# A change to a kernel

A Trainium2 kernel in raw Bass for eight cores. Each change is traced through the code before it is run; then its result is given, and at the end why.

## The inputs

From the reference program:

~~~python
D_MODEL = 2048
BATCH = 2
SEQ = 8192
DEPTH = 1
HEAD_DIM = 128
BLOCK = 128
EPS = 1e-6
DIL_PATTERNS = ((128, 1), (512, 4), (2048, 16))
N_GROUPS = len(DIL_PATTERNS)
A_HEADS_PER_GROUP = 8
A_HEADS = N_GROUPS * A_HEADS_PER_GROUP
A_WIDTH = A_HEADS * HEAD_DIM
A_OUT = A_HEADS_PER_GROUP * HEAD_DIM
B_Q_HEADS = 16
B_KV_HEADS = 2
B_GROUP = B_Q_HEADS // B_KV_HEADS
B_WINDOW = 128
B_Q_WIDTH = B_Q_HEADS * HEAD_DIM
B_KV_WIDTH = B_KV_HEADS * HEAD_DIM
D_FF = 4 * D_MODEL
N_ATTN_HEADS = B_Q_HEADS + A_HEADS
OFF_QA = 0
OFF_KA = OFF_QA + A_WIDTH
OFF_VA = OFF_KA + A_WIDTH
OFF_QB = OFF_VA + A_WIDTH
OFF_KB = OFF_QB + B_Q_WIDTH
OFF_VB = OFF_KB + B_KV_WIDTH
OFF_GA = OFF_VB + B_KV_WIDTH
OFF_GB = OFF_GA + D_MODEL
IN_COLS = OFF_GB + D_MODEL
kernel_name = "hybrid_dilated_swa_sink_gated_block"
def setup_inputs(seed: int = 0) -> dict:
    key = jax.random.key(seed)
    ks = jax.random.split(key, 15)
    f32 = jnp.float32
    def w(k, shape, fan_in):
        return jax.random.normal(k, shape, f32) * (fan_in ** -0.5)
    def gain(k, shape):
        return 1.0 + 0.1 * jax.random.normal(k, shape, f32)
    return {
        "x": jax.random.normal(ks[0], (BATCH, SEQ, D_MODEL), f32),
        "norm1_g": gain(ks[1], (DEPTH, D_MODEL)),
        "w_in": w(ks[2], (DEPTH, D_MODEL, IN_COLS), D_MODEL),
        "q_norm_a": gain(ks[3], (DEPTH, HEAD_DIM)),
        "k_norm_a": gain(ks[4], (DEPTH, HEAD_DIM)),
        "q_norm_b": gain(ks[5], (DEPTH, HEAD_DIM)),
        "k_norm_b": gain(ks[6], (DEPTH, HEAD_DIM)),
        "sinks_b": 0.5 * jax.random.normal(ks[7], (DEPTH, B_Q_HEADS), f32),
        "w_branch_a": w(ks[8], (DEPTH, A_OUT, D_MODEL), A_OUT),
        "w_branch_b": w(ks[9], (DEPTH, B_Q_WIDTH, D_MODEL), B_Q_WIDTH),
        "w_out": w(ks[10], (DEPTH, D_MODEL, D_MODEL), D_MODEL),
        "norm2_g": gain(ks[11], (DEPTH, D_MODEL)),
        "w_ff1": w(ks[12], (DEPTH, D_MODEL, D_FF), D_MODEL),
        "w_ff2": w(ks[13], (DEPTH, D_FF, D_MODEL), D_FF),
    }
~~~

## The kernel

This version passes the check below. Parts that the changes do not touch are left out, as marked.

~~~python
import math
from contextlib import ExitStack
from dataclasses import dataclass
import numpy as np
import ml_dtypes
import concourse.bass as bass
import concourse.mybir as mybir
from concourse.bass_utils import run_bass_kernel_spmd
F32 = mybir.dt.float32
BF16 = mybir.dt.bfloat16
AF = mybir.ActivationFunctionType
ALU = mybir.AluOpType
D = 2048
NCH = 16
TOWN = 2048
TEXT = 4096
DFF = 8192
EPS = 1e-6
NEG = -1.0e9
N_CORES = 8
OFF_QA, OFF_KA, OFF_VA, OFF_QB, OFF_KB, OFF_VB, OFF_GA, OFF_GB = 0, 3072, 6144, 9216, 11264, 11520, 11776, 13824
IN_COLS = 15872
class Grp:
    def __init__(self, name, d, halo, nheads):
        self.name, self.d, self.halo, self.nheads = name, d, halo, nheads
        self.start = TOWN - halo
        self.L = (halo + TOWN) // d
        self.Lq = TOWN // d
        self.nb = self.Lq // 128 + 1
        self.nblk = d * self.nb
        self.ktot = halo + TOWN
# ... lines 32 to 34 left out
GB = Grp("b", 1, 128, 2)
AGRPS = [GA0, GA1, GA2]
def alibi_slopes():
    i = np.arange(1, 41, dtype=np.float32)
    return (2.0 ** (-8.0 * i / 40)).astype(np.float32)
NPIECE = 124
NV = {"a0": 8, "a1": 8, "a2": 8, "b": 2}
STEPS, NG, TAIL, QLEAD = 160, 128, 20, 6
# ... lines 43 to 45 left out
    done = 0
# ... lines 47 to 50 left out
        done = want
# ... lines 52 to 56 left out
    for kind, i in jobs:
# ... lines 58 to 61 left out
    def __init__(self, nc, base, limit):
        self.nc, self.base, self.limit, self.n = nc, base, limit, 0
    def at(self, name, shape, dtype, off):
        nbytes = int(np.prod(shape[1:])) * (4 if dtype == F32 else 2)
        assert off % 32 == 0 and self.base + off + nbytes <= self.limit, (name, off, nbytes)
        self.n += 1
        return self.nc.alloc_sbuf_tensor_at(f"{name}_{self.n}", list(shape), dtype, offset=self.base + off)
def ap_of(t):
    return t if isinstance(t, bass.AP) else t[:]
def custom_ap(base_ap, extra_off, dims):
    a = ap_of(base_ap)
    return bass.AP(a.tensor, a.offset + extra_off, [list(a.ap[0])] + [list(x) for x in dims])
class Q:
    def __init__(self, eng):
        self.eng, self.seen = eng, {}
    def wait_ge(self, sem, value):
        if self.seen.get(sem.name, 0) < value:
            self.seen[sem.name] = value
            self.eng.wait_ge(sem, value)
# ... lines 81 to 103 left out
    def __init__(self, n, limits):
        self.free, self.usable, self.limits = list(range(n)), set(range(n)), limits
        self.of, self.use, self.next = {}, {}, 0
        self.total = [0] * 16
# ... lines 108 to 121 left out
NOST = 6
# ... lines 123 to 126 left out
        self.done = {}
# ... lines 128 to 143 left out
    def add(self, kind, **kw):
        it = Item(kind, **kw)
        self.order.append(it)
        return it
    def load(self, upto=NPIECE):
        for p in self.slots.fill(upto):
            s = self.slots.of[p]
            self.add("wload", i=p, stage=s, n=self.slots.use[p], mm=self.slot_done.get(s, ()))
    def release(self, pieces, mm):
        for p, ev in zip(pieces, mm):
            s = self.slots.of[p]
            self.slot_done[s] = ev
            self.slot_last[s] = len(self.order)
            if s in self.slots.usable:
                self.slots.free.append(s)
        self.load()
    def main_bank(self):
        b = self.main % self.ring
        self.main += 1
        return b
    def flush(self):
        while self.pending:
            it = self.pending.pop(0)
            if it.kind == "ep":
                lo, cnt = self.sum_ring
                b = lo + self.nsum % cnt
                self.nsum += 1
                it.sum_bank, it.sum_free = b, self.bank_free[b]
                self.bank_free[b] = ("f_ln", it.n)
            self.order.append(it)
# ... lines 174 to 188 left out
    def proj(self, piece, t0, n, dst, halo_copy=False, **kw):
        self.nf += 1
        b = self.main_bank()
        it = Item("proj", n=self.nf, pieces=(piece,), t0=t0, ncols=n, bank=b, bank_free=self.bank_free[b],
                  job=dst, halo_copy=halo_copy, **kw)
        self.order.append(it)
        self.flush()
        self.add("proj2", job=it)
        self.bank_free[b] = ("f_out", self.nf)
        self.pending.append(Item("ep", n=self.nf, job=it))
# ... lines 199 to 216 left out
    def put_out(self, it, idx):
        s = self.no % NOST
        self.no += 1
        it.stage, it.stage_use, it.pieces = s, self.o_uses[s], (idx,)
        self.o_uses[s] += 1
        self.o_stored[idx].append((s, 16 * self.o_uses[s]))
    def add_pv(self, st):
        g, h, _, is_b, slot, _ = UNITS[st // 4]
        it = self.add("pv", i=st // 4, j=st % 4, n=st)
        if is_b:
            self.put_out(it, slot)
        return [(h, c) for c in range(4)] if g is GA2 and st % 4 == 3 else []
    def add_fin(self, h, c):
        self.put_out(self.add("fin", i=h, j=c), h)
    def build(self):
        self.norm_stage()
        self.key_stage()
        self.attention_stage()
# ... lines 235 to 239 left out
        def va(sl, j):
            nonlocal vb
            self.values(GA2, j, tuple(4 * sl + i for i in range(4)), 512, 512 * sl, vb % 4)
            vb += 1
        def tr(j):
            for half in range(2):
                b = 4 + (2 * j + half) % 4
                self.add("tr", i=j, j=half, bank=b, bank_free=self.bank_free[b])
                self.bank_free[b] = ("x_tc1", j + 1) if half else ("x_tc0", j + 1)
# ... lines 249 to 287 left out
    def v_slab(self, g, pieces, ncols, col0):
        for blk in range(g.nblk):
            r, jb = divmod(blk, g.nb)
            t0 = g.start + g.d * 128 * jb + r
            self.flush()
            self.values(g, blk, pieces, ncols, col0, self.main_bank(), t0, t0 == TOWN - 128)
        self.v_stored[g.name] = list(self.stage_uses)
        self.release(pieces, [("v_mm", self.nv)] * len(pieces))
# ... lines 296 to 343 left out
        def job(kind, i):
            p = piece_of[kind, i // 4]
            if kind == "q":
                self.proj(p, TOWN + 512 * (i % 4), 512, ("q", UNITS[i // 4][0], i // 4, 512 * (i % 4)),
                          first=i % 4 == 0)
                ev = ("f_mm", self.nf)
            else:
                self.gate(i, p)
                ev = ("g_mm", self.ng)
            if last_of[kind, i // 4] == (kind, i):
                self.release((p,), [ev])
        self.add("prep", i=0)
        self.add("prep", i=1)
        for kind, i in plan:
# ... lines 358 to 398 left out
TSLOT = 12
B11, B21, B22, T1, T2, T3, T4 = range(7)
PRODUCT = {"P1": (0, "A11", B11, True), "P2": (0, "A12", B21, False), "P6": (1, "S2", T2, True),
           "P7": (1, "A21", T3, False), "P4": (1, "A22", T4, False), "P5": (2, "S1", T1, True),
           "P3": (2, "S4", B22, False)}
BRANCH = {"a11": (6, "Wa0", 0), "a12": (7, "Wa0", 1), "a21": (6, "Wa1", 0), "a22": (7, "Wa1", 1)}
QUARTER = {"11": (0, 0), "12": (0, 1), "21": (1, 0), "22": (1, 1)}
# ... lines 406 to 418 left out
class Tail:
    def __init__(self, plan):
        self.quads = []
        nd = ne = nu = na = ncb = 0
        for p in range(2):
            stages = [("D", 0), ("E", 0)] + [(k, s) for s in range(4) for k in "UY"]
            for kind, s in stages:
                src = 80 * p + 8 if kind == "U" else len(self.quads) - 8
                for n in range(8):
                    self.quads.append(Quad(len(self.quads), p, kind, n, s, nd, ne, nu, na, ncb, src))
                    nd += kind == "D"
                    ne += kind == "E"
                    nu += kind == "U"
                    na += kind in "EY"
                    ncb += kind in "DEU"
        self.prod, nprod, release = {}, 0, []
# ... lines 435 to 453 left out
        for q in self.quads:
            for name in self.blocks(q) + ["S1", "S2", "S4"]:
                if n < TSLOT:
                    k, ev = first[n], None
                else:
                    i, was, done = freed[n - TSLOT]
                    k, ev = self.slot[i, was], (done, 4 * i + 4)
                self.slot[q.i, name], self.slot_free[q.i, name] = k, ev
                if name[0] != "S":
# ... lines 463 to 465 left out
    def blocks(self, q):
        return ["A21", "A22", "A11", "A12"] + (["Wa0", "Wa1"] if q.kind == "D" else [])
    def products(self, q):
        names = [(q.i, "P1")]
        if q.i and self.quads[q.i - 1].kind != "D":
            names.append((q.i - 1, "P4"))
        if q.kind == "D":
            rest = ["P6", "P5", "a11", "a12", "P7", "P2", "a21", "a22", "P3", "P4"]
        else:
            rest = ["P6", "P5", "P2", "P7", "P3"] + (["P4"] if q.i == 159 else [])
        return names + [(q.i, x) for x in rest]
def area_of(n):
    return (n + 6) % 8
SLOPES = alibi_slopes()
UNITS = []
# ... lines 481 to 485 left out
NU = len(UNITS)
def attn_blocks(g, f):
    if g.d == 1:
        return [(128 * (4 * f + j), 4 * f + j, 4 * f + j + 1, 4 * f + j, 4 * f + j + 1) for j in range(4)]
    if g.d == 4:
        return [(512 * f + 128 * j, 5 * f + j, 5 * f + j + 1, 5 * f + j, 5 * f + j + 1) for j in range(4)]
    return [(128 * r, 2 * r, 2 * r + 1, r, 16 + r) for r in range(4 * f, 4 * f + 4)]
def count_steps(kind_of):
    seen, out = {}, []
    for st in range(STEPS):
        k = kind_of(st)
        seen[k] = seen.get(k, 0) + 1
        out.append((k, seen[k]))
    return out
def step_kind(st):
    g = UNITS[st // 4][0]
    return "b" if g is GB else "a0" if g is GA0 else "a12"
STEP_N = count_steps(step_kind)
OUT_FREE = {"b": "o_b", "a0": "o_a0", "a12": "o_add"}
SUM_FREE = {"b": "r_ln", "a0": "d_copy", "a12": "d_add"}
def build_program():
    nc = bass.Bass("TRN2", target_bir_lowering=False, dynamic_dma_scratch_size=4096)
    def dram(name, shape, dt, kind):
        return nc.dram_tensor(name, list(shape), dt, kind=kind).ap()
# ... lines 510 to 533 left out
    quads = tail.quads
    psum = [nc.alloc_psum_tensor(f"bank{i}", [128, 512], F32) for i in range(8)]
    CB = 4224
# ... lines 537 to 545 left out
    A = Area(nc, CB + 1216, 229344)
    W0, OWN, HAL = 0, 32768, 98304
    RX = HAL + 65536
    VST = RX + 32768
    G1 = VST + 4096
    RTAB = G1 + 8192
# ... lines 552 to 563 left out
    KEYB = {"a0": 4352, "a1": 5120, "a2": 8192, "b": 4352}
# ... lines 565 to 574 left out
    PT = [A.at(f"PT{i}", [128, 1024], BF16, off + 16384 + 2048 * i) for i in range(2)]
# ... lines 576 to 578 left out
    PS = [A.at(f"PS{i}", [128, 512], BF16, (W0 + 31744, off + 20480)[i]) for i in range(2)]
# ... lines 580 to 584 left out
    tw = [A.at(f"tw{i}", [128, 1024], BF16, W0 + 2048 * i) for i in range(TSLOT)]
    s1 = [A.at(f"s1{i}", [128, 512], F32, W0 + 24576 + 2048 * i) for i in range(2)]
    t16 = A.at("t16", [128, 512], F32, W0 + 28672)
    U = A.at("U", [128, 7, 8, 512], BF16, OWN)
    t15 = A.at("t15", [128, 512], F32, OWN + 57344)
    r2b = A.at("r2b", [128, 1024], F32, OWN + 59392)
    x12 = [A.at(f"x12{i}", [128, 512], BF16, OWN + 63488 + 1024 * i) for i in range(2)]
    H = A.at("H", [128, 7, 8, 512], BF16, HAL)
    ACC = HAL + 57344
    acc = [A.at(f"acc{i}", [128, 2, 1024], F32, ACC + 8192 * i) for i in range(8)]
    oA = [A.at(f"oA{p}", [128, 8, 1024], BF16, ACC + (0, 49152)[p]) for p in range(2)]
    gt = [[A.at(f"gt{p}{i}", [128, 2, 2, 1024], F32, ACC + (16384, 0)[p] + 16384 * i) for i in range(2)]
# ... lines 597 to 600 left out
    S = {}
    es = ExitStack()
    def sems(*names):
        for name in names:
            S[name] = es.enter_context(nc.semaphore(name))
    sems("c_id", "c_g1", "c_gvec", "c_sink", "c_g2", "c_rtab")
    for pre, n in (("x_in", 3), ("w_in", TSLOT), ("v_out", 8), ("k_out", 2), ("z_out", 6), ("o_out", NOST), ("o_in", 5),
                   ("gt_in", 2), ("xr_in", 8), ("y_out", 8)):
        sems(*[f"{pre}{i}" for i in range(n)])
    sems(*[f"kin_{g.name}" for g in AGRPS + [GB]], *[f"vin_{g.name}" for g in AGRPS + [GB]])
    sems("ones", "x_sq", "x_ln", "x_rstd", "x_norm", "x_tr", "x_tc0", "x_tc1", "hb", "gvs", "esx")
    sems("v_mm", "v_act", "v_dve", "f_mm", "f_sq", "f_sum", "f_ln", "f_rb", "f_out", "g_mm", "g_act", "g_dve")
    sems("e_c", "e_p", "s_mm", "p_exp", "p_t", "p_s", "pv_mm", "ps_mm", "r_ln", "r_rec", "o_b", "o_a0", "d_copy",
         "o_add", "d_add", "n_ln", "n_rec", "o_fin")
    sems("prod", "wsum", "snap", "t16", "t15", "comb", "ocomb")
    sems("sig", "m_ga", "m_c", "m_gb", "m_add")
    sems("acc_t", "acc11", "acc22", "acc12", "acc21", "h2", "sqe", "sqacc", "hl_hi", "hl_lo", "n2_sum", "n2_ln", "n2_exp")
    sems("uc", "u_relu", "u_act", "u12", "vmul", "rmul")
    def after(e, ev):
        if ev:
            e.wait_ge(S[ev[0]], ev[1])
    def weight(p):
        return w[plan.slots.of[p]]
    def weight_in(e, p):
        e.wait_ge(S[f"w_in{plan.slots.of[p]}"], 16 * plan.slots.use[p])
    def hsl(c, t0, n):
        return hH[:, c, t0:t0 + n] if t0 < TOWN else hO[:, c, t0 - TOWN:t0 - TOWN + n]
    def perm(tile, d, L, u0, n):
        if d == 1:
            return tile[:, u0:u0 + n]
        return custom_ap(tile, u0 // d, [[1, n // d], [L, d]])
    def step_free(st, names, bank):
        if st == 0:
            return plan.attn_free[bank]
        kind, n = STEP_N[st - 1]
        return names[kind], n
    def head_slots(e, idx, stored, sem):
        for s, v in stored[idx]:
            e.wait_ge(S[f"{sem}{s}"], v)
    nquad = len(quads)
    def prod_done(e, i, name):
        e.wait_ge(S["prod"], tail.prod[i, name])
    def slot_ready(e, q, name):
        ev = tail.slot_free[q.i, name]
        k = tail.slot[q.i, name]
        if ev:
            e.wait_ge(S["prod"], ev[0])
            e.wait_ge(S["wsum"], ev[1])
        else:
            after(e, plan.slot_done[k // 2])
            if k in plan.slot_done:
                after(e, plan.slot_done[k])
    def block_in(e, q, name):
        k = tail.slot[q.i, name]
        old = plan.slots.total[k] if k < len(w) else 0
        e.wait_ge(S[f"w_in{k}"], 16 * (old + tail.slot_use[q.i, name]))
    def wblock(q, name):
        return tw[tail.slot[q.i, name]]
    def weight_sum(e, eng, q, x):
        name, a, b, op = (("S1", "A21", "A22", ALU.add), ("S2", "S1", "A11", ALU.subtract),
                          ("A21", "A11", "A21", ALU.subtract), ("S4", "A12", "S2", ALU.subtract))[x]
        for src in (a, b):
            if src[0] == "A":
                block_in(e, q, src)
        e.wait_ge(S["wsum"], 4 * q.i + x)
        if name[0] == "S":
            slot_ready(e, q, name)
        eng.tensor_tensor(out=wblock(q, name)[:], in0=wblock(q, a)[:], in1=wblock(q, b)[:], op=op).then_inc(S["wsum"], 1)
    def head_comb(e, eng, p, x):
        if p:
            prod_done(e, quads[80 * p - 9].i, "P4")
        e.wait_ge(S["ocomb"], 4 * p + x)
        if x == 0:
# ... lines 674 to 684 left out
        eng.tensor_tensor(out=H[:, o, :, :], in0=H[:, a, :, :], in1=H[:, b, :, :],
                          op=ALU.subtract).then_inc(S["ocomb"], 1)
    def operand_in(e, q, op, c):
        if q.kind == "D":
# ... lines 689 to 692 left out
            return
        by = quads[q.src + c]
        if op in (T1, T2, T3, T4):
            e.wait_ge(S["comb"], 4 * by.kc + {T1: 1, T3: 2, T2: 3, T4: 4}[op])
# ... lines 697 to 702 left out
    def operand_free(e, q):
        if q.kind == "D" and q.p == 0:
            e.wait_ge(S["g_mm"], NG)
        else:
            prod_done(e, quads[q.i - q.n - 1].i, "P4")
    def nsqacc(q, x):
        return 30 * q.p + max(0, 4 * q.n + x + 1 - 2)
    def pe_program(eng):
# ... lines 711 to 811 left out
        def bank_ready(q, r):
            b = 3 * (q.i % 2) + r
            if q.i < 2:
                after(e, {4: ("p_exp", 2 * STEPS - 1), 5: ("p_exp", 2 * STEPS)}.get(b, plan.bank_free[b]))
                return
            o = quads[q.i - 2]
            if o.kind == "D":
                e.wait_ge(S[("m_gb", "m_c", "m_c")[r]], (4 * o.kd + 2, 3 * o.kd + 3, 3 * o.kd + 2)[r])
            elif o.kind == "U":
                e.wait_ge(S[("u_relu", "uc", "uc")[r]], 3 * o.ku + (1, 3, 2)[r])
            else:
                e.wait_ge(S[("acc11", "acc21", "acc12")[r]], o.ka + 1)
        def product(q, name):
            r, wname, op, first = PRODUCT[name]
            pb = psum[3 * (q.i % 2) + r]
            if wname in ("A11", "A12", "A22"):
                block_in(e, q, wname)
            else:
                e.wait_ge(S["wsum"], 4 * q.i + {"S1": 1, "S2": 2, "A21": 3, "S4": 4}[wname])
            if first:
                bank_ready(q, r)
            elif name == "P2":
                e.wait_ge(S["snap"], q.i + 1)
            elif name == "P7":
                e.wait_ge(S["t16"], q.i + 1)
            elif name == "P3":
                e.wait_ge(S["t15"], q.i + 1)
            elif q.kind == "D":
                e.wait_ge(S["m_c"], 3 * q.kd + 1)
            elif q.kind == "U":
                e.wait_ge(S["uc"], 3 * q.ku + 1)
            else:
                e.wait_ge(S["acc22"], q.ka + 1)
            src = U if q.kind in "EY" else H
            for c in range(8):
                operand_in(e, q, op, c)
                mm = eng.matmul(psum[3 * (q.i % 2) + r][:, :], lhsT=wblock(q, wname)[:, 128 * c:128 * c + 128],
                                rhs=src[:, op, c, :], start=first and c == 0, stop=c == 7,
                                skip_group_check=not first)
            mm.then_inc(S["prod"], 1)
# ... lines 852 to 880 left out
    def act_program(eng):
# ... lines 882 to 994 left out
        def snapshot(q):
            if q.i >= 2:
# ... lines 997 to 1001 left out
                else:
                    e.wait_ge(S["t16"], o.i + 1)
                    e.wait_ge(S["t15"], o.i + 1)
                    e.wait_ge(S["acc_t"], 3 * o.ka + 3)
            else:
                after(e, plan.slot_done[6])
            prod_done(e, q.i, "P1")
            eng.copy(out=s1[q.i % 2][:], in_=psum[3 * (q.i % 2)][:, :]).then_inc(S["snap"], 1)
        def sigmoids(kd):
            p, n = divmod(kd, 8)
            e.wait_ge(S[f"gt_in{kd % 2}"], 32 * (kd // 2 + 1))
            for j in range(2):
                g = gt[p][kd % 2][:, j, :, :]
                eng.activation(out=g, in_=g, func=AF.Sigmoid).then_inc(S["sig"], 1)
        def second_norm(q, x):
            o, t = QUARTER[x]
            y = ("11", "22", "12", "21").index(x)
            a = acc[area_of(q.n)][:, o, 512 * t:512 * t + 512]
            e.wait_ge(S["acc" + x], q.ka + 1)
            e.wait_ge(S["c_g2"], 16)
            if x == "12":
# ... lines 1023 to 1035 left out
            else:
# ... lines 1037 to 1040 left out
                elif q.p:
                    e.wait_ge(S["u_act"], 96)
                    e.wait_ge(S["vmul"], 32)
                else:
                    for z in range(NOST):
# ... lines 1046 to 1048 left out
        def up(q, x):
            y = ("11", "22", "21").index(x)
            operand_free(e, q)
            if x == "11":
                prod_done(e, q.i, "P2")
                src, dst = psum[3 * (q.i % 2)][:, :], rt[0][:]
                e.wait_ge(S["sqacc"], 30 * (q.p + 1))
                e.wait_ge(S["u_act"], 3 * q.ku)
            else:
                src = dst = t15[:] if x == "22" else s1[q.i % 2][:]
                e.wait_ge(S["uc"], 3 * q.ku + y + 1)
            if q.s == 0 and q.n in (4, 5):
                e.wait_ge(S["n2_sum"], 2 * q.p + 2)
            eng.activation(out=dst, in_=src, func=AF.Relu).then_inc(S["u_relu"], 1)
            e.wait_ge(S["u_relu"], 3 * q.ku + y + 1)
            eng.activation(out=U[:, (B11, B22, B21)[y], q.n, :], in_=dst, func=AF.Square).then_inc(S["u_act"], 1)
        def norm_factors(p):
            for t in range(2):
                r = r2b[:, 512 * t:512 * t + 512]
                e.wait_ge(S["n2_sum"], 2 * p + t + 1)
                eng.activation(out=r, in_=psum[6 + t][:, :], func=AF.Ln, scale=1.0 / D, bias=EPS).then_inc(S["n2_ln"], 1)
            for t in range(2):
                r = r2b[:, 512 * t:512 * t + 512]
                e.wait_ge(S["n2_ln"], 2 * p + t + 1)
                eng.activation(out=vb[t], in_=r, func=AF.Exp).then_inc(S["n2_exp"], 1)
            for t in range(2):
                r = r2b[:, 512 * t:512 * t + 512]
                eng.activation(out=r, in_=r, func=AF.Exp, scale=-1.0).then_inc(S["n2_exp"], 1)
# ... lines 1077 to 1096 left out
    def gate_stage_free(e, job):
        e.wait_ge(S[f"z_out{job.stage}"], 16 * job.stage_use)
        if job.stage_use == 0 and job.stage < 2:
            for s in (2 * job.stage, 2 * job.stage + 1):
                e.wait_ge(S[f"v_out{s}"], 16 * plan.v_total[s])
        elif job.stage_use == 0:
            e.wait_ge(S["f_sum"], plan.nf)
            e.wait_ge(S["f_out"], plan.nf)
    def dve_program(eng):
# ... lines 1106 to 1108 left out
        for it in order:
# ... lines 1110 to 1139 left out
            elif k == "ep":
                job = it.job
                nn, r = job.ncols, rb[(n - 1) % 3][:, 0:job.ncols]
                src = psum[job.bank][:, 0:nn]
                e.wait_ge(S["f_rb"], n)
                if job.job[0] == "k":
# ... lines 1146 to 1159 left out
                if g.d > 1:
                    src = src.rearrange("p (u r) -> p u r", r=g.d)
                    r = r.rearrange("p (u r) -> p u r", r=g.d)
                eng.scalar_tensor_tensor(out=dst, in0=src, scalar=gcol, in1=r, op0=ALU.mult,
                                         op1=ALU.mult).then_inc(S["f_out"], 1)
            elif k == "gate2" and it.job.stage % 2 == 1:
# ... lines 1166 to 1169 left out
            elif k == "scores":
                u, f = it.i, it.j
                g, p, s = UNITS[u][0], n % 2, u % 2
                if g is GA2:
                    e_prev = custom_ap(Ep[s], 0, [[0, 4], [1, 128]])
                elif g.d == 4 or f == 0:
                    e_prev = Ep[s][:]
                else:
# ... lines 1178 to 1229 left out
                    eng.tensor_tensor(out=ov, in0=po, in1=ov, op=ALU.add).then_inc(S["o_add"], 1)
                    e.wait_ge(S["ps_mm"], n + 1)
                    e.wait_ge(S["d_copy"], 4 * (h + 1))
                    e.wait_ge(S["d_add"], nadd)
                    eng.tensor_tensor(out=dv, in0=pd, in1=dv, op=ALU.add).then_inc(S["d_add"], 1)
                    nadd += 1
            elif k == "fin":
                h, c = it.i, it.j
                cs = slice(512 * c, 512 * c + 512)
                e.wait_ge(S["n_rec"], 4 * h + c + 1)
                e.wait_ge(S["o_add"], 8 * (h + 1))
                out_stage_free(e, it)
                eng.tensor_tensor(out=ost[it.stage][:], in0=Oacc[:, cs], in1=Dacc[:, cs],
                                  op=ALU.mult).then_inc(S["o_fin"], 1)
            elif k == "ocomb":
                for x in range(4):
                    head_comb(e, eng, 0, x)
            elif k == "tsum":
                for x in range(4):
                    weight_sum(e, eng, quads[0], x)
        def bank(q, r):
            return psum[3 * (q.i % 2) + r][:, :]
        def kept_sums(q, x):
            e.wait_ge(S["snap"], q.i + 1)
            prod_done(e, q.i, "P6" if x == "t16" else "P5")
            if q.i == 0:
                if x == "t16":
                    for z in range(NOST):
                        e.wait_ge(S[f"o_out{z}"], 16 * plan.o_uses[z])
                else:
                    e.wait_ge(S["g_mm"], NG)
            if x == "t15" and q.i and quads[q.i - 1].kind == "U":
                e.wait_ge(S["u_act"], 3 * quads[q.i - 1].ku + 2)
            eng.tensor_tensor(out=(t16 if x == "t16" else t15)[:], in0=bank(q, 1 if x == "t16" else 2),
                              in1=s1[q.i % 2][:], op=ALU.add).then_inc(S[x], 1)
        def combine(q, x):
            buf = H if q.kind == "E" else U
            n = 4 * q.kc + x
            f = x12[q.kc % 2][:]
            if x == 0:
                if q.kind == "E":
                    e.wait_ge(S["h2"], 4 * q.ke + 3)
                elif q.kind == "U":
                    e.wait_ge(S["u12"], q.ku + 1)
                    e.wait_ge(S["u_act"], 3 * q.ku + 1)
                else:
                    e.wait_ge(S["m_add"], 4 * q.kd + 3)
                operand_free(e, q)
                o, a, b = T1, f, buf[:, B11, q.n, :]
            elif x == 1:
                if q.kind == "U":
                    e.wait_ge(S["u_act"], 3 * q.ku + 2)
                o, a, b = T3, buf[:, B22, q.n, :], f
            elif x == 2:
                e.wait_ge(S["comb"], 4 * q.kc + 1)
                o, a, b = T2, buf[:, B22, q.n, :], buf[:, T1, q.n, :]
            else:
                if q.kind == "E":
                    e.wait_ge(S["h2"], 4 * q.ke + 4)
                elif q.kind == "U":
                    e.wait_ge(S["u_act"], 3 * q.ku + 3)
                    if q.s == 0 and q.n >= 6:
                        e.wait_ge(S["vmul"], 32 * q.p + 16)
                else:
                    e.wait_ge(S["m_add"], 4 * q.kd + 4)
                e.wait_ge(S["comb"], 4 * q.kc + 3)
                o, a, b = T4, buf[:, B21, q.n, :], buf[:, T2, q.n, :]
            eng.tensor_tensor(out=buf[:, o, q.n, :], in0=a, in1=b, op=ALU.subtract).then_inc(S["comb"], 1)
        def next_sum(q, x):
            if q.i + 1 < nquad:
                weight_sum(e, eng, quads[q.i + 1], x)
        def merge_quad(q):
            p, kd = q.p, q.kd
            g = gt[p][kd % 2]
            def gate(j, x):
                o, t = QUARTER[x]
                return g[:, j, o, 512 * t:512 * t + 512]
            def branch_a(x):
                b, _, _ = BRANCH["a" + x]
                prod_done(e, q.i, "a" + x)
                e.wait_ge(S["sig"], 2 * kd + 2)
                eng.tensor_tensor(out=gate(0, x), in0=psum[b][:, :], in1=gate(0, x), op=ALU.mult).then_inc(S["m_ga"], 1)
            def gate_b(x, src):
                e.wait_ge(S["sig"], 2 * kd + 2)
                eng.tensor_tensor(out=gate(1, x), in0=src, in1=gate(1, x), op=ALU.mult).then_inc(S["m_gb"], 1)
            def merged(x, dst):
                eng.tensor_tensor(out=dst, in0=gate(0, x), in1=gate(1, x), op=ALU.add).then_inc(S["m_add"], 1)
            operand_free(e, q)
            kept_sums(q, "t16")
            kept_sums(q, "t15")
            branch_a("11")
            branch_a("12")
            next_sum(q, 0)
            prod_done(e, q.i, "P7")
            e.wait_ge(S["t15"], q.i + 1)
            eng.tensor_tensor(out=t15[:], in0=bank(q, 1), in1=t15[:], op=ALU.add).then_inc(S["m_c"], 1)
            e.wait_ge(S["m_c"], 3 * kd + 1)
            gate_b("22", t15[:])
            next_sum(q, 1)
            next_sum(q, 2)
            prod_done(e, q.i, "P2")
            gate_b("11", bank(q, 0))
            e.wait_ge(S["m_ga"], 4 * kd + 1)
            e.wait_ge(S["m_gb"], 4 * kd + 2)
            merged("11", U[:, B11, q.n, :])
            branch_a("21")
            next_sum(q, 3)
            branch_a("22")
            e.wait_ge(S["m_ga"], 4 * kd + 4)
            merged("22", U[:, B22, q.n, :])
            prod_done(e, q.i, "P3")
            e.wait_ge(S["t16"], q.i + 1)
            eng.tensor_tensor(out=t16[:], in0=bank(q, 2), in1=t16[:], op=ALU.add).then_inc(S["m_c"], 1)
            e.wait_ge(S["m_c"], 3 * kd + 2)
            gate_b("12", t16[:])
            e.wait_ge(S["m_gb"], 4 * kd + 3)
            merged("12", x12[q.kc % 2][:])
            combine(q, 0)
            combine(q, 1)
            combine(q, 2)
            prod_done(e, q.i, "P4")
            eng.tensor_tensor(out=s1[q.i % 2][:], in0=bank(q, 1), in1=s1[q.i % 2][:], op=ALU.add).then_inc(S["m_c"], 1)
            e.wait_ge(S["m_c"], 3 * kd + 3)
            gate_b("21", s1[q.i % 2][:])
            e.wait_ge(S["m_gb"], 4 * kd + 4)
            merged("21", U[:, B21, q.n, :])
            combine(q, 3)
        def acc_of(q, x):
            o, t = QUARTER[x]
            return acc[area_of(q.n)][:, o, 512 * t:512 * t + 512]
        def acc_ready(q):
            if q.kind == "E":
                e.wait_ge(S[f"xr_in{area_of(q.n)}"], 16 * (q.p + 1))
            elif q.s == 0:
                e.wait_ge(S["vmul"], 32 * q.p + 32)
            else:
                e.wait_ge(S["acc21"], q.ka - 7)
        def acc_kept(q):
            acc_ready(q)
            for x, t, done in (("22", t15, "t15"), ("12", t16, "t16"), ("21", s1[q.i % 2], "t16")):
                e.wait_ge(S[done], q.i + 1)
                if q.kind == "Y" and q.s:
                    e.wait_ge(S["acc" + x], q.ka - 7)
                a = acc_of(q, x)
                eng.tensor_tensor(out=a, in0=a, in1=t[:], op=ALU.add).then_inc(S["acc_t"], 1)
        def acc_sum(q, x):
            name, r, kept = {"11": ("P2", 0, 0), "22": ("P7", 1, 1), "12": ("P3", 2, 2), "21": ("P4", 1, 3)}[x]
            prod_done(e, q.i, name)
            e.wait_ge(S["acc_t"], 3 * q.ka + kept)
            a = acc_of(q, x)
            eng.tensor_tensor(out=a, in0=bank(q, r), in1=a, op=ALU.add).then_inc(S["acc" + x], 1)
        def up21(q):
            prod_done(e, q.i, "P4")
            e.wait_ge(S["snap"], q.i + 1)
            eng.tensor_tensor(out=s1[q.i % 2][:], in0=bank(q, 1), in1=s1[q.i % 2][:], op=ALU.add).then_inc(S["uc"], 1)
        def split_squares(p):
            for t in range(2):
                sq_ = r2b[:, 512 * t:512 * t + 512]
                hi, lo = hl[t]
                e.wait_ge(S["sqacc"], 30 * p + 30)
                prod_done(e, quads[80 * p + 15].i, "P4")
                eng.tensor_copy(out=hi, in_=sq_).then_inc(S["hl_hi"], 1)
                e.wait_ge(S["hl_hi"], 2 * p + t + 1)
                eng.tensor_tensor(out=lo, in0=sq_, in1=hi, op=ALU.subtract).then_inc(S["hl_lo"], 1)
        for q in quads:
            if q.kind == "D":
                if q.i:
                    acc_sum(quads[q.i - 1], "21") if quads[q.i - 1].kind == "Y" else None
                merge_quad(q)
                continue
            prev = quads[q.i - 1]
            if prev.kind in "EY":
                acc_sum(prev, "21")
            elif prev.kind == "U":
                up21(prev)
            kept_sums(q, "t16")
            if prev.kind in "EU":
                combine(prev, 3)
            kept_sums(q, "t15")
            if q.kind in "EY":
                acc_kept(q)
            for x in range(3):
                next_sum(q, x)
            if q.kind == "U":
                prod_done(e, q.i, "P7")
                e.wait_ge(S["t15"], q.i + 1)
                eng.tensor_tensor(out=t15[:], in0=bank(q, 1), in1=t15[:], op=ALU.add).then_inc(S["uc"], 1)
                next_sum(q, 3)
                prod_done(e, q.i, "P3")
                e.wait_ge(S["t16"], q.i + 1)
                eng.tensor_tensor(out=t16[:], in0=bank(q, 2), in1=t16[:], op=ALU.add).then_inc(S["uc"], 1)
                e.wait_ge(S["uc"], 3 * q.ku + 2)
                eng.scalar_tensor_tensor(out=x12[q.kc % 2][:], in0=t16[:], scalar=0.0, in1=t16[:], op0=ALU.max,
                                         op1=ALU.mult).then_inc(S["u12"], 1)
                for x in range(3):
                    combine(q, x)
                if q.s == 0 and q.n == 0:
                    split_squares(q.p)
            else:
                acc_sum(q, "11")
                acc_sum(q, "22")
                next_sum(q, 3)
                acc_sum(q, "12")
                if q.kind == "E":
                    for x in range(3):
                        combine(q, x)
                elif q.s == 3 and q.p == 0 and 3 <= q.n < 7:
                    head_comb(e, eng, 1, q.n - 3)
        acc_sum(quads[-1], "21")
    def out_stage_free(e, it):
        e.wait_ge(S[f"o_out{it.stage}"], 16 * it.stage_use)
        if it.stage_use == 0 and it.stage >= 3:
            after(e, plan.slot7_done)
    def sp_program(eng):
        e = Q(eng)
        nb_b = nfin = 0
        def xload(j):
            if j >= 3:
                e.wait_ge(S["x_norm"], j - 2)
            eng.dma_start(out=xt[j % 3][:], in_=xe[128 * j:128 * j + 128, :]).then_inc(S[f"x_in{j % 3}"], 16)
        eng.dma_start(out=ident[:], in_=ident_in[:, :]).then_inc(S["c_id"], 16)
        for it in order:
# ... lines 1452 to 1485 left out
            elif k == "vload":
# ... lines 1487 to 1493 left out
                if it.g is GA2:
                    for jb in range(2):
                        src = vn["a2"][it.i, TOWN * jb:TOWN * jb + TOWN, :].rearrange("(p r) c -> p r c", r=16)
                        eng.dma_start(out=Vt["a2"][:, 16 * jb:16 * jb + 16, :], in_=src).then_inc(sem, 16)
                else:
                    eng.dma_start(out=Vt[it.g.name][:, :, :], in_=vn[it.g.name][it.i]).then_inc(sem, 16)
# ... lines 1500 to 1507 left out
        def heads_in(p):
            t0 = 1024 * p
            for op, i0, t in ((B11, 8, 0), (B21, 16, 0), (B22, 16, 1), (T3, 8, 1)):
                k = 4 if op == T3 else 1 + op
                eng.dma_start(out=H[:, op, :, :],
                              in_=oTd[i0:i0 + 8, :, t0 + 512 * t:t0 + 512 * t + 512].rearrange("i p t -> p i t")
                              ).then_inc(S[f"o_in{k}"], 16)
        def branch_heads_in(p):
            eng.dma_start(out=oA[p][:, :, :], in_=oTd[0:8, :, 1024 * p:1024 * p + 1024].rearrange("i p t -> p i t")
                          ).then_inc(S["o_in0"], 16)
        def gates_in(kd):
            p, n = divmod(kd, 8)
            for j in range(2):
                eng.dma_start(out=gt[p][kd % 2][:, j, :, :],
                              in_=gz[16 * j + n:16 * j + n + 9:8, :, 1024 * p:1024 * p + 1024].rearrange(
                                  "h p t -> p h t")).then_inc(S[f"gt_in{kd % 2}"], 16)
        def residual_in(p, n):
            eng.dma_start(out=acc[area_of(n)][:, :, :],
                          in_=xT_in[n:n + 9:8, :, 1024 * p:1024 * p + 1024].rearrange("h p t -> p h t")
                          ).then_inc(S[f"xr_in{area_of(n)}"], 16)
        def store(p, n, o, t, count):
            eng.dma_start(out=out[n + 8 * o, :, 1024 * p + 512 * t:1024 * p + 512 * (t + count)],
                          in_=acc[area_of(n)][:, o, 512 * t:512 * (t + count)]).then_inc(S[f"y_out{area_of(n)}"], 16)
        e.wait_ge(S["s_mm"], 2 * STEPS)
        e.wait_ge(S["p_t"], 2 * STEPS)
# ... lines 1533 to 1541 left out
        for p in range(2):
# ... lines 1543 to 1557 left out
            for n in (0, 1) if p else (2, 3):
                prod_done(e, d7.i, "a22")
                residual_in(p, n)
            for n in (2, 3) if p else (4, 5):
# ... lines 1562 to 1566 left out
            if p:
                for n in (6, 7):
                    e.wait_ge(S[f"y_out{area_of(n)}"], 48)
                    residual_in(p, n)
            else:
                prod_done(e, quads[71].i, "P4")
                heads_in(1)
            for n in range(8):
# ... lines 1575 to 1598 left out
    def out_store(eng, it):
        eng.dma_start(out=oTd[it.pieces[0], :, 512 * it.j:512 * it.j + 512], in_=ost[it.stage][:]
                      ).then_inc(S[f"o_out{it.stage}"], 16)
    def pool_program(eng):
        e = Q(eng)
        def wload(p, s, freed):
            after(e, freed)
            eng.dma_start(out=w[s][:], in_=w_in[p]).then_inc(S[f"w_in{s}"], 16)
        def block_load(q, name):
            slot_ready(e, q, name)
            if q.kind == "D" and name[0] == "W":
                src = w_ba[q.n, int(name[2])]
            else:
                x = ("A21", "A22", "A11", "A12").index(name)
                src = {"D": w_bb, "E": w_out, "U": w_ff1, "Y": w_ff2}[q.kind][8 * q.s + q.n, x]
            eng.dma_start(out=wblock(q, name)[:], in_=src).then_inc(S[f"w_in{tail.slot[q.i, name]}"], 16)
        def add_squares(q, x):
            y = ("11", "22", "12", "21").index(x)
            if q.n == 0 and y < 2:
                return
            m = nsqacc(q, y)
            t = QUARTER[x][1]
            dst = r2b[:, 512 * t:512 * t + 512]
            e.wait_ge(S["sqe"], 4 * q.ke + y + 1)
            e.wait_ge(S["sqacc"], m - 1)
            eng.tensor_tensor(out=dst, in0=dst, in1=rt[m % 2][:], op=ALU.add).then_inc(S["sqacc"], 1)
        def scale_up(p, m):
            t, rest = divmod(m, 16)
            n, o = divmod(rest, 2)
            t = 1 - t
            a = acc[area_of(n)][:, o, 512 * t:512 * t + 512]
            e.wait_ge(S["n2_exp"], 4 * p + 2)
            e.wait_ge(S["h2"], 32 * p + 32)
            e.wait_ge(S["sqe"], 32 * p + 32)
            eng.tensor_tensor(out=a, in0=a, in1=vb[t], op=ALU.mult).then_inc(S["vmul"], 1)
        def scale_down(q, x):
            o, t = QUARTER[x]
            a = acc[area_of(q.n)][:, o, 512 * t:512 * t + 512]
            e.wait_ge(S["acc" + x], q.ka + 1)
            e.wait_ge(S["n2_exp"], 4 * q.p + 4)
            eng.tensor_tensor(out=a, in0=a, in1=r2b[:, 512 * t:512 * t + 512], op=ALU.mult).then_inc(S["rmul"], 1)
        for it in order:
            if it.kind == "wload":
                if it.i == 4:
                    e.wait_ge(S["x_in2"], 16)
                wload(it.i, it.stage, it.mm)
            elif it.kind == "tload":
                for name in tail.blocks(quads[0]):
                    block_load(quads[0], name)
            elif it.kind == "gate2":
                job = it.job
                e.wait_ge(S["g_dve" if job.stage % 2 else "g_act"], job.evict_n)
                eng.dma_start(out=gz[job.i, :, 512 * job.j:512 * job.j + 512], in_=zst[job.stage][:]
                              ).then_inc(S[f"z_out{job.stage}"], 16)
        for name in tail.blocks(quads[1]):
            block_load(quads[1], name)
        nv = 0
        for q in quads:
            prev = quads[q.i - 1]
            if q.i and prev.kind == "E":
                add_squares(prev, "21")
            elif q.i and prev.kind == "Y" and prev.s == 3:
                scale_down(prev, "21")
            for name in tail.blocks(quads[q.i + 2]) if q.i + 2 < nquad else []:
                block_load(quads[q.i + 2], name)
                if q.kind == "U" and q.s == 0 and q.n >= 2 and nv < 32 * q.p + 32:
                    scale_up(q.p, nv - 32 * q.p)
                    nv += 1
            if q.kind == "U" and q.s == 0 and q.n >= 2:
                for _ in range(2):
                    if nv < 32 * q.p + 32:
                        scale_up(q.p, nv - 32 * q.p)
                        nv += 1
            if q.kind == "E":
                for x in ("11", "22", "12"):
                    add_squares(q, x)
            elif q.kind == "Y" and q.s == 3:
                for x in ("11", "22", "12"):
                    scale_down(q, x)
        scale_down(quads[-1], "21")
    with nc.Block() as block:
        @block.sync
        def _(e):
            sp_program(e)
        @block.gpsimd
        def _(e):
            pool_program(e)
        @block.scalar
        def _(e):
            act_program(e)
        @block.vector
        def _(e):
            dve_program(e)
        @block.tensor
        def _(e):
            pe_program(e)
    return nc
def piece_columns():
    out = []
# ... lines 1698 to 1711 left out
    for kind, i in c_order()[0]:
        out.append(("c", qcol[i] if kind == "q" else OFF_GA + 128 * i, 0))
    return out
def tile_w_in(w):
    out = np.empty((NPIECE, 128, 2048), np.float32)
    for i, (kind, c0, c) in enumerate(piece_columns()):
        if kind == "c":
            out[i] = w[:, c0:c0 + 128].reshape(16, 128, 128).transpose(1, 0, 2).reshape(128, 2048)
        else:
            nk, ncol = (4, 512) if kind == "v" else (8, 256)
            out[i] = w[128 * nk * c:128 * nk * (c + 1), c0:c0 + ncol].reshape(nk, 128, ncol).transpose(
                1, 0, 2).reshape(128, 2048)
    return out
def quad_blocks(w, nq):
    t = w.reshape(2, 8, 128, 2, nq, 128).transpose(4, 3, 0, 2, 1, 5).reshape(nq, 2, 2, 128, 1024)
    return np.ascontiguousarray(np.stack([t[:, 1, 0], t[:, 1, 1], t[:, 0, 0], t[:, 0, 1]], axis=1))
def make_rtab(has_prev):
    kk = np.arange(128)[:, None].astype(np.float64)
    qq = np.arange(128)[None, :].astype(np.float64)
    cur = np.where(qq >= kk, -(qq - kk), NEG)
    prev_a = np.where(qq <= kk, -(128 + qq - kk), NEG)
    prev_b = np.where(qq < kk, -(128 + qq - kk), NEG)
    neg = np.full((128, 128), NEG)
    ha = prev_a if has_prev else neg
    hb = prev_b if has_prev else neg
    return np.ascontiguousarray(np.stack([cur, prev_a, prev_b, ha, hb], axis=1).astype(np.float32))
# ... lines 1738 to 1767 left out
_CACHE = {}
def kernel(**inputs):
    if "nc" not in _CACHE:
        _CACHE["nc"] = build_program()
    nc = _CACHE["nc"]
    maps = make_in_maps(**inputs)
    res = run_bass_kernel_spmd(nc, maps, core_ids=list(range(N_CORES)))
    outp = np.zeros((2, 4 * TOWN, D), np.float32)
    for c in range(N_CORES):
        b, s = divmod(c, 4)
        outp[b, s * TOWN:(s + 1) * TOWN] = res.results[c]["out"].reshape(D, TOWN).T
    return outp
~~~

## The check

Each version is built for the chip and then run in the instruction-level simulator with its race detector on. The run must end, and the outputs must be finite and agree with the reference within bounds. A version can fail by a data race, a semaphore race, a deadlock, NaN or inf, wrong values, a read of memory that it has not written, or a refusal by the build. The simulator fills memory that was never written with NaN and refuses most reads of bytes that still belong to an earlier tile.

## Change 1, to the kernel above

~~~diff
--- before.py
+++ after.py
@@ -1260,6 +1260,8 @@
                     e.wait_ge(S["g_mm"], NG)
             if x == "t15" and q.i and quads[q.i - 1].kind == "U":
                 e.wait_ge(S["u_act"], 3 * quads[q.i - 1].ku + 2)
+            elif q.i and quads[q.i - 1].kind == "Y":
+                e.wait_ge(S["acc_t"], 3 * quads[q.i - 1].ka + 3)
             eng.tensor_tensor(out=(t16 if x == "t16" else t15)[:], in0=bank(q, 1 if x == "t16" else 2),
                               in1=s1[q.i % 2][:], op=ALU.add).then_inc(S[x], 1)
         def combine(q, x):
@@ -1357,24 +1359,21 @@
         def acc_of(q, x):
             o, t = QUARTER[x]
             return acc[area_of(q.n)][:, o, 512 * t:512 * t + 512]
-        def acc_ready(q):
+        def acc_kept(q):
+            e.wait_ge(S[f"xr_in{area_of(q.n)}"], 16 * (q.p + 1))
+            for x, t, done in (("21", s1[q.i % 2], "t16"), ("12", t16, "t16"), ("22", t15, "t15")):
+                e.wait_ge(S[done], q.i + 1)
+                a = acc_of(q, x)
+                eng.tensor_tensor(out=a, in0=a, in1=t[:], op=ALU.add).then_inc(S["acc_t"], 1)
+        def acc_sum(q, x):
+            name, r, kept = {"11": ("P2", 0, 0), "22": ("P7", 1, 3), "12": ("P3", 2, 2), "21": ("P4", 1, 1)}[x]
+            prod_done(e, q.i, name)
             if q.kind == "E":
                 e.wait_ge(S[f"xr_in{area_of(q.n)}"], 16 * (q.p + 1))
             elif q.s == 0:
                 e.wait_ge(S["vmul"], 32 * q.p + 32)
             else:
-                e.wait_ge(S["acc21"], q.ka - 7)
-        def acc_kept(q):
-            acc_ready(q)
-            for x, t, done in (("22", t15, "t15"), ("12", t16, "t16"), ("21", s1[q.i % 2], "t16")):
-                e.wait_ge(S[done], q.i + 1)
-                if q.kind == "Y" and q.s:
-                    e.wait_ge(S["acc" + x], q.ka - 7)
-                a = acc_of(q, x)
-                eng.tensor_tensor(out=a, in0=a, in1=t[:], op=ALU.add).then_inc(S["acc_t"], 1)
-        def acc_sum(q, x):
-            name, r, kept = {"11": ("P2", 0, 0), "22": ("P7", 1, 1), "12": ("P3", 2, 2), "21": ("P4", 1, 3)}[x]
-            prod_done(e, q.i, name)
+                e.wait_ge(S["acc" + x], q.ka - 7)
             e.wait_ge(S["acc_t"], 3 * q.ka + kept)
             a = acc_of(q, x)
             eng.tensor_tensor(out=a, in0=bank(q, r), in1=a, op=ALU.add).then_inc(S["acc" + x], 1)
@@ -1406,7 +1405,7 @@
             if prev.kind in "EU":
                 combine(prev, 3)
             kept_sums(q, "t15")
-            if q.kind in "EY":
+            if q.kind == "E":
                 acc_kept(q)
             for x in range(3):
                 next_sum(q, x)
@@ -1637,6 +1636,16 @@
             e.wait_ge(S["acc" + x], q.ka + 1)
             e.wait_ge(S["n2_exp"], 4 * q.p + 4)
             eng.tensor_tensor(out=a, in0=a, in1=r2b[:, 512 * t:512 * t + 512], op=ALU.mult).then_inc(S["rmul"], 1)
+        def add_kept(q, x):
+            n, src, done = {"21": (1, s1[q.i % 2], "snap"), "12": (2, t16, "t16"), "22": (3, t15, "t15")}[x]
+            o, t = QUARTER[x]
+            a = acc[area_of(q.n)][:, o, 512 * t:512 * t + 512]
+            e.wait_ge(S[done], q.i + 1)
+            if q.s:
+                e.wait_ge(S["acc" + x], q.ka - 7)
+            else:
+                e.wait_ge(S["vmul"], 32 * q.p + 32)
+            eng.tensor_tensor(out=a, in0=a, in1=src[:], op=ALU.add).then_inc(S["acc_t"], 1)
         for it in order:
             if it.kind == "wload":
                 if it.i == 4:
@@ -1653,14 +1662,20 @@
         for name in tail.blocks(quads[1]):
             block_load(quads[1], name)
         nv = 0
+        kept_at = {"A21": "21", "A22": "12", "A11": "22"}
         for q in quads:
             prev = quads[q.i - 1]
+            if q.kind == "Y" and q.i + 2 >= nquad:
+                for x in ("21", "12", "22"):
+                    add_kept(q, x)
             if q.i and prev.kind == "E":
                 add_squares(prev, "21")
             elif q.i and prev.kind == "Y" and prev.s == 3:
                 scale_down(prev, "21")
             for name in tail.blocks(quads[q.i + 2]) if q.i + 2 < nquad else []:
                 block_load(quads[q.i + 2], name)
+                if q.kind == "Y" and name in kept_at:
+                    add_kept(q, kept_at[name])
                 if q.kind == "U" and q.s == 0 and q.n >= 2 and nv < 32 * q.p + 32:
                     scale_up(q.p, nv - 32 * q.p)
                     nv += 1
~~~

### Trace

1. The hunks, in order.
 - `kept_sums` gains `elif q.i and quads[q.i - 1].kind == "Y"`, a wait on `acc_t`. It guards `t16`/`t15`.
 - `acc_ready` is dropped. `acc_kept` keeps only the `xr_in` wait and adds in the order 21, 12, 22.
 - `acc_sum` takes over the `xr_in`/`vmul`/`acc`x waits, and its `kept` numbers become 22→3, 12→2, 21→1.
 - The DVE loop calls `acc_kept` for E quads only.
 - Pool gains `add_kept`: it reads `s1`, `t16`, `t15`, updates `acc` and increments `acc_t`.
 - The Pool loop calls it after the loads of A21, A22 and A11 of quad q+2, or up front for the last two quads.

2. Numbering. Each p has 80 quads: D 0–7, E 8–15, U s=0 16–23, Y s=0 24–31, and so on up to Y s=3 72–79; p=1 starts with D at 80. `ka` counts E and Y, so quad 15 has ka 7, quad 24 has ka 8, quad 79 has ka 39, and quad 88 has ka 40.

3. Hunk 1: can DVE overwrite `t16` or `t15` while Pool still reads them? For quad 25, `kept_sums` waits for `acc_t` ≥ 3·8+3 = 27, the last of quad 24's three adds, on both the t16 and the t15 call. When the previous quad is U, Pool reads neither buffer for it. Closed: `acc_sum(quads[24], "22")` has already waited for the same 27, and the new wait asks for no more.

4. `s1`: Pool's "21" add reads `s1[q.i % 2]` after `snap` ≥ q.i+1. The next writer of that half is the snapshot of q+2. The printed branch of it waits for `acc_t` ≥ `3 * o.ka + 3`; the branch heads are left out. Only ACT's snapshot writes `s1` for a Y quad, since `up21` and the merge write it for U and D quads. The changed wait from `t16` to `snap` covers the producer.

5. `acc_t` now has two incrementing engines. Is the handover ordered?
 - E to Y: Pool's first `add_kept` (quad 24) waits for `vmul` ≥ 32. Its `scale_up` adds wait for `h2` ≥ 32, and ACT produces `h2` behind all of the `acc`x sums of the E quads. `acc_sum(…, "22")` had waited for `acc_t` 3·ka+3, so all 24 DVE increments come first.
 - Y to E: DVE must pass `acc_sum(quads[79], "22")`, which waits for 120, before reaching quad 88.
 No mixed count arises.

6. `acc` itself. Pool adds into an area after `acc`x ≥ ka−7 (s>0) or `vmul` ≥ 32p+32 (s=0). DVE sums into the same quarter after `acc_t` reaches 3·ka + 1, 2 or 3 for 21, 12 or 22; Pool issues in that order. "11" has kept 0 and no Pool add. The operands are fp32 SBUF tiles, so the Trainium skill's rule in "PSUM" that GpSimd may not touch PSUM is respected.

7. Now the placement among Pool loads. Pool works its queue in order, so `add_kept(q, "22")` cannot start until `block_load(quads[q+2], "A11")` has passed `slot_ready`. What does that wait need? `ev = (done, 4 * i + 4)` for the freed entry `freed[n - TSLOT]`: a product count and `wsum` ≥ 4·i+4, with i the quad of the freed block. How `freed` is filled is in the left-out part of `__init__`; the PE product order from `products` is printed.

8. Steady case, quad 24. Let N be the number of allocations before q. Each non-D quad allocates 7 (A21, A22, A11, A12, S1, S2, S4); a D quad allocates 9. Taking entries in product order, all earlier quads but A22(q−1) are freed before P1(q), so the entries run:
 - N−1: A11(q), by P1
 - N: A22(q−1), by P4(q−1)
 - N+1: S2, by P6
 - N+2: S1, by P5
 - N+3: A12, by P2
 - N+4: A21, by P7
 - N+5: S4, by P3
 - N+6: A11(q+1), by P1(q+1)
 - N+7: A22(q), by P4(q)
 Quad q+2's allocations start at N+14, hence at entry N+2. A21 needs P5(q), A22 needs P2(q) and A11 needs P7(q), with `wsum` 4q+4. P7 waits for `t16` and `wsum`, not for Pool's adds; `wsum` 4q+4 was issued by DVE in iteration q−1. So the three loads pass, the adds follow, and P4(q), which waits for `acc22`, can run. No cycle for quads whose q+1 has 7 blocks.

9. Quad 78: q+2 = 80 is D, but the allocation count before 80 is still N+14, so the first three loads are as in step 8. Wa0 and Wa1 come after all three adds. Closes.

10. Quad 79, the last Y of p=0. Here q+1 = 80 is D with 9 allocations, so quad 81 starts at N+7+9 = N+16, hence at entry N+4. A21(81) takes A21(79)'s slot, after P7(79). A22(81) takes S4(79)'s, after P3(79). A11(81) takes entry N+6: A11(80), with P1(80) and `wsum` ≥ 4·80+4 = 324.

11. Who brings `wsum` to 324? It is the fourth sum of quad 80, `next_sum(q, 3)` in DVE's iteration for q=79. The DVE lines there are `acc_sum(q, "11")`, `acc_sum(q, "22")`, `next_sum(q, 3)`. `acc_sum(q, "22")` waits for `acc_t` ≥ 3·39+3 = 120.

12. Who brings `acc_t` to 120? Only Pool's `add_kept(quads[79], "22")`, placed after `block_load(quads[81], "A11")`. Pool has made 118 and 119 (after A21 and A22) and is waiting for `wsum` 324. DVE has `wsum` at 323 and is waiting for `acc_t` 120. Neither queue can skip its head, so this is a cycle.

13. Does the finding hang on the unseen order of `freed`? Up to quad 79 there are N+7 blocks, filling entries 0 to N+6. P4(79) follows P1(80) in `products`, since quad 79 is not D. Entry N+6 is therefore A11(80) or, if the list is ordered per quad, A22(79). A22(79) needs P4(79), which waits for `e.wait_ge(S["acc22"], q.ka + 1)`, that is, the very sum DVE is stuck in. Both readings close the loop. Could the wait already be met by an earlier larger count? `wsum` is serialised by `4 * q.i + x`, so 324 needs that one instruction.

14. Remaining places. The previous code had no such loop: `acc_kept` ran on DVE, waiting on nothing Pool does after the A11 load. For 158 and 159 the adds come first in Pool's iteration, which has no loads, so the program's end is guarded while the p boundary is not. The E path's order and `kept` numbers agree (21→1, 12→2, 22→3).

15. Weighing: buffers, `acc` quarters and shared `acc_t` counts are ordered by printed waits. The cycle at quad 79 depends on no timing and would be met on every schedule about halfway through the tail. The forecast is that the run stops with Pool on `wsum` and DVE on `acc_t`, and PE, ACT and SP waiting behind them. What remains uncertain is the unseen filling of `freed`.

Verdict before the run: it deadlocks (chance of passing: 6 in 100).

### Result

The version deadlocked.

~~~text
DeadlockException: Deadlock detected!
simulate(): machine quiescent with 5 timeline(s) still parked — deadlock:
  Core 0: DVE waits for PL, PL waits for DVE.
  Core 0: DVE is stuck at I-16434 (EventSemaphore, just before kernel.py:1379): acc_t (Sem227) is 119 and must be >= 120. PL I-2819 (TensorTensor, kernel.py:1648) would add 1, but comes 3 instructions after I-2816, where PL is stuck; 120 more instructions would add to it.
  Core 0: PL is stuck at I-2816 (EventSemaphore, just before kernel.py:1613): wsum (Sem216) is 323 and must be >= 324. DVE I-16438 (TensorTensor, kernel.py:668) would add 1, but comes 4 instructions after I-16434, where DVE is stuck; 316 more instructions would add to it.
  Core 0: SP is stuck at I-1049 (EventSemaphore, just before kernel.py:1528): rmul (Sem245) is 28 and must be >= 30. PL I-2827 (TensorTensor, kernel.py:1638) would add 1, but comes 11 instructions after I-2816, where PL is stuck; 35 more instructions would add to it.
  Core 0: ACT is stuck at I-9399 (EventSemaphore, just before kernel.py:1015): gt_in1 (Sem149) is 128 and must be >= 160. SP I-1057 (DMACopy, kernel.py:1520) would add 16, but comes 8 instructions after I-1049, where SP is stuck; 7 more instructions would add to it.
  Core 0: PE is stuck at I-40764 (EventSemaphore, just before kernel.py:848): acc22 (Sem229) is 39 and must be >= 40. DVE I-16435 (TensorTensor, kernel.py:1379) would add 1, but comes 1 instruction after I-16434, where DVE is stuck; 40 more instructions would add to it.
~~~

## Trying a fix

Steps 10 to 13 found it. DVE at line 1379 holds `acc_t` 119 and needs 120, quad 79's "22" add; Pool at line 1613 holds `wsum` 323 and needs 324, quad 80's fourth sum. The add must leave that load's shadow, without delaying `scale_down(prev, "21")`, whose `rmul` SP awaits.

~~~diff
--- before.py
+++ after.py
@@ -1666,14 +1666,15 @@
         for q in quads:
             prev = quads[q.i - 1]
-            if q.kind == "Y" and q.i + 2 >= nquad:
-                for x in ("21", "12", "22"):
-                    add_kept(q, x)
+            early = q.kind == "Y" and (q.i + 2 >= nquad or quads[q.i + 1].kind == "D")
             if q.i and prev.kind == "E":
                 add_squares(prev, "21")
             elif q.i and prev.kind == "Y" and prev.s == 3:
                 scale_down(prev, "21")
+            if early:
+                for x in ("21", "12", "22"):
+                    add_kept(q, x)
             for name in tail.blocks(quads[q.i + 2]) if q.i + 2 < nquad else []:
                 block_load(quads[q.i + 2], name)
-                if q.kind == "Y" and name in kept_at:
+                if q.kind == "Y" and not early and name in kept_at:
                     add_kept(q, kept_at[name])
                 if q.kind == "U" and q.s == 0 and q.n >= 2 and nv < 32 * q.p + 32:
~~~

Quad 79's three adds now wait only for its own `snap`, `t16`, `t15` and earlier `acc` sums, none of which needs quad 81's loads. `acc_t` reaches 120, DVE issues sum 324, and the A11 load follows. `not early` keeps three counts per quad. For quads 158 and 159 the adds follow `scale_down`, whose `acc21` count DVE issues first. The main risk is a race or a wrong value in the second half, which the stop hid. Chance of passing: 87 in 100.

The patched version passed the check.

The run confirms that the patch cures the fault and that the second half of the tail passes; the patched version was not run on a chip. All three adds of quad 79 now precede quad 81's loads, though only the third had to, so quad 81's first two loads also wait for adds that they did not need. No run needed the move for quads 158 and 159. "whose `rmul` SP awaits" is false of the stop: quad 78's last `scale_down` had already brought `rmul` to 28, and SP's 30 needs quad 79's own. "wait only" omits what stands ahead in Pool's queue: `scale_down(prev, "21")` and quad 80's loads.

## Why change 1 failed

The deciding rule comes from the code and the message: each engine's stream stops at its unmet wait, so work queued behind a load inherits that load's waits. Before the change, `acc_kept` ran on DVE ahead of `acc_sum`, outside Pool's queue of loads. A chip running these waits would hang too (not run); the Trainium skill's page on hangs lists unsatisfiable semaphore waits as a cause.

The trace in hindsight. Steps 10 to 12 decided it, and the message bears them out.

Step 13 is false in "N+7 blocks, filling entries 0 to N+6": in step 8's product order, entry N+6 is A11(80) and A22(79) is entry N+7. Only the per-quad reading fills 0 to N+6.

Step 5 is false in "`scale_up` adds": `scale_up` multiplies, with `op=ALU.mult`. Step 1 is false in "keeps only the `xr_in` wait": `acc_kept` also keeps `e.wait_ge(S[done], q.i + 1)`.

The result settles the doubt about `freed`: A22(79) would have asked for 4·79+4 = 320, already met, so the awaited value fits A11(80). Steps 8 to 10 rested on that unseen order, step 4 on left-out lines of `snapshot`, and step 5 on left-out lines of `second_norm`. The patched version's pass supports the orderings of steps 3 to 6 in the second half too.

To carry over. When work that another engine waits for is placed behind slot-gated loads in one queue, trace which earlier block frees each slot, especially where the number of allocations per iteration changes. Check that the freeing event does not come after the wait on that work.
